# A change to a kernel

A Trainium2 kernel in raw Bass. Each change is traced through the code before it is run; then its result is given, and at the end why.

## The inputs

From the reference program:

~~~python
D_MODEL = 2048
BATCH = 1
SEQ = 512
DEPTH = 1
CHUNK = 64
QBLK = 128
N_MIXERS = 3
EPS = 1e-6
MLA_HEADS = 16
MLA_Q_LORA = 512
MLA_KV_LORA = 512
MLA_NOPE = 128
MLA_ROPE = 64
MLA_V = 128
ROPE_THETA = 10000.0
CONV_WIDTH = 3
SSM_D_INNER = 2 * D_MODEL
SSM_HEAD_DIM = 64
SSM_HEADS = SSM_D_INNER // SSM_HEAD_DIM
SSM_GROUPS = 8
SSM_STATE = 128
SSM_CONV = 4
SSM_CONV_DIM = SSM_D_INNER + 2 * SSM_GROUPS * SSM_STATE
SSM_IN_DIM = 2 * SSM_D_INNER + 2 * SSM_GROUPS * SSM_STATE + SSM_HEADS
MLP_HIDDEN = 4 * D_MODEL
N_MLA_LAYERS = len(range(0, DEPTH, N_MIXERS))
N_CONV_LAYERS = len(range(1, DEPTH, N_MIXERS))
N_SSM_LAYERS = len(range(2, DEPTH, N_MIXERS))
kernel_name = "hybrid_mla_shortconv_ssd_trunk"
~~~

The reference program's inputs, by name, type and shape:

~~~text
x: float32 [1, 512, 2048]
c: float32 [1, 2048]
positions: int32 [1, 512]
ada_w: float32 [1, 2, 2048, 6144]
ada_b: float32 [1, 2, 6144]
norm_pre: float32 [1, 2, 2048]
norm_post: float32 [1, 2, 2048]
mla_w_down: float32 [1, 2048, 1088]
mla_q_norm: float32 [1, 512]
mla_w_uq: float32 [1, 512, 3072]
mla_kv_norm: float32 [1, 512]
mla_w_ukv: float32 [1, 512, 4096]
mla_w_o: float32 [1, 2048, 2048]
conv_w_in: float32 [0, 2048, 6144]
conv_w: float32 [0, 3, 2048]
conv_w_out: float32 [0, 2048, 2048]
ssm_w_in: float32 [0, 2048, 10304]
ssm_conv_w: float32 [0, 4, 6144]
ssm_conv_b: float32 [0, 6144]
ssm_dt_bias: float32 [0, 64]
ssm_a_log: float32 [0, 64]
ssm_d: float32 [0, 64]
ssm_norm: float32 [0, 4096]
ssm_w_out: float32 [0, 4096, 2048]
mlp_up: float32 [1, 2048, 8192]
mlp_down: float32 [1, 8192, 2048]
~~~

## The kernel

This version passes the check below. Parts that the changes do not touch are left out, as marked.

~~~python
from contextlib import ExitStack
import concourse.bass as bass
from concourse import mybir
F32 = mybir.dt.float32
F32R = mybir.dt.float32r
I32 = mybir.dt.int32
ALU = mybir.AluOpType
ACT = mybir.ActivationFunctionType
AX_X = mybir.AxisListType.X
P = 128
D = 2048
KT = D // P
TOK = 512
TT = TOK // P
LORA = 512
LT = LORA // P
HEADS = 16
# ... lines 18 to 23 left out
PAIRS = HEADS // 2
HIDDEN = 4 * D
CH = 512
CHUNKS = HIDDEN // CH
SCALE = float(QD) ** -0.5
EPS = 1e-6
# ... lines 30 to 32 left out
UNIT = 2048
# ... lines 34 to 37 left out
U_MLP = 12 + 4 * (PAIRS - 1) + 2
# ... lines 39 to 41 left out
C_B = 0
C_C = N_B
C_PRE = C_C + KT
C_POST = C_PRE + 2 * KT
# ... lines 46 to 48 left out
S_QN, S_KN, S_QR, S_V, S_PT, S_AO = (0, 2), (4, 6), (8, 9), (10, 12), (14, 18), (22, 24)
# ... lines 50 to 55 left out
def trunk(nc, x, c, positions, ada_w, ada_b, norm_pre, norm_post, w_down, q_norm, w_uq, kv_norm,
          w_ukv, w_o, mlp_up, mlp_down, inv_freq, out):
    ctx = ExitStack()
    def sb(name, shape, dt=F32):
        return ctx.enter_context(nc.sbuf_tensor(name, shape, dt))
    def sem(name):
        return ctx.enter_context(nc.semaphore(name))
    big = sb("big", [P, 32, 512], F32R)
    y = sb("y", [P, TT, D])
    lat = sb("lat", [P, 2, 8, 512], F32R)
    raw = sb("raw", [P, 2, UNIT])
    split = sb("split", [P, 2, 2, UNIT], F32R)
    ada = sb("ada", [P, 2, UNIT])
    scr = sb("scr", [P, 5 * 512])
    krope = sb("krope", [P, 2, 2, 512], F32R)
    trig = sb("trig", [P, 2, TOK])
    acc = sb("acc", [P, 2, 512])
    ident = sb("ident", [P, P])
    ones = sb("ones", [P, P])
    mask_u = sb("mask_u", [P, P], F32R)
# ... lines 76 to 88 stand in the diff
    raw_full = [sem(f"raw_full{s}") for s in range(2)]
    ada_full = [sem(f"ada_full{s}") for s in range(3)]
    consts = sem("consts")
    ones_done = sem("ones_done")
    hi_done, lo_done, unit_used = sem("hi_done"), sem("lo_done"), sem("unit_used")
    ada_step = sem("ada_step")
    col_ps, col_saved = sem("col_ps"), sem("col_saved")
    par_ps, par_cols = sem("par_ps"), sem("par_cols")
    dve_own = sem("dve_own")
    c_exp = sem("c_exp")
    ss_done, var_done, sd_done, xn_done = sem("ss_done"), sem("var_done"), sem("sd_done"), sem("xn_done")
    xt_ps, xt_out = sem("xt_ps"), sem("xt_out")
    mod_done, h_hi, h_lo = sem("mod_done"), sem("h_hi"), sem("h_lo")
    down_ps, lat_out, sq_sum, lat_sum = (sem(n) for n in ("down_ps", "lat_out", "sq_sum", "lat_sum"))
    lat_var, lat_sd, lat_mul, lat_hi, lat_lo = (sem(n) for n in ("lat_var", "lat_sd", "lat_mul", "lat_hi", "lat_lo"))
    ang_done, trig_done = sem("ang_done"), sem("trig_done")
    kr_ps, kr_rot, kr_hi, kr_lo = sem("kr_ps"), sem("kr_rot"), sem("kr_hi"), sem("kr_lo")
    y_zero = sem("y_zero")
    pj_ps, pj_hi, pj_lo, q_rot = sem("pj_ps"), sem("pj_hi"), sem("pj_lo"), sem("q_rot")
# ... lines 108 to 119 stand in the diff
    up, dn = mlp_up[0], mlp_down[0]
    xt_view = y[:].rearrange("p t (k c) -> p k t c", c=P)
    def rows(w, r0, n, c0, cols):
        return w[r0:r0 + n * P, c0:c0 + cols].rearrange("(k p) n -> p k n", p=P)
    def raw_of(u, n, cols):
        return raw[:, u % 2, :n * cols].rearrange("p (k n) -> p k n", k=n)
    def halves(s, n, cols):
        return [split[:, s, i, :n * cols].rearrange("p (k n) -> p k n", k=n) for i in (0, 1)]
    def product(o, st, mv, first, last):
        nc.tensor.matmul(o, st[0], mv[1], start=first, stop=False)
        nc.tensor.matmul(o, st[0], mv[0], start=False, stop=False)
        return nc.tensor.matmul(o, st[1], mv[0], start=False, stop=last)
    def h_of(k):
# ... lines 133 to 138 stand in the diff
        r = raw[:, slot, :8 * 192].rearrange("p (k n) -> p k n", k=8)
        s = [split[:, slot, i, :].rearrange("p (k n) -> p k n", k=8) for i in (0, 1)]
        parts = [(r[:, :, 0:P], [s[0][:, :, 0:P], s[1][:, :, 0:P]])]
        r2 = r[:, :, P:192].rearrange("p k (h e) -> p k h e", h=2)
# ... lines 143 to 152 left out
        return y[:, n // 4, (n % 4) * 512:(n % 4 + 1) * 512]
    def lat_square(n):
        return y[:, 2, n * 512:(n + 1) * 512] if n < 4 else ada[:, 1, (n - 4) * 512:(n - 3) * 512]
    def lat_row(i, j):
# ... lines 157 to 162 stand in the diff
        def unit(u, src_list, slot, full=None):
            if not isinstance(u, int) or u >= 2:
                sp.wait_ge(lo_done, u - 1)
            for dst, src in src_list:
                sp.dma_start(dst, src).then_inc(full or raw_full[slot], 16)
        def ada_unit(m, slot, src, ring=2):
            if not isinstance(m, int):
                sp.wait_ge(ada_step, 4 * (m - 1))
            elif m == 2:
                sp.wait_ge(ang_done, 1)
            elif m >= ring:
                sp.wait_ge(ada_step, 4 * (m + 1 - ring))
            sp.dma_start(ada_slot(slot).rearrange("p (k n) -> p k n", k=4), src).then_inc(ada_full[slot], 16)
        b_rows = ada_b.rearrange("l s (r e) -> (l s r) e", e=P)
        sp.dma_start(scr[0:KT, P:2 * P], c.rearrange("b (r e) -> (b r) e", e=P)).then_inc(par_full, 16)
        sp.dma_start(scr[0:N_B, 0:P], b_rows).then_inc(par_full, 16)
        o = KT
        for a, n in ((norm_pre.rearrange("l s (r e) -> (l s r) e", e=P), 2 * KT),
# ... lines 181 to 183 left out
            sp.dma_start(scr[o:o + n, P:2 * P], a).then_inc(par_full, 16)
            o += n
        sp.dma_start(stat[:, 0:1], inv_freq).then_inc(par_full, 16)
        sp.dma_start(scr[:, 512:1024].bitcast(I32), positions.broadcast_to([P, TOK])).then_inc(par_full, 16)
        for t in range(TT):
            sp.dma_start(y[:, t, :], x2[t * P:(t + 1) * P, :]).then_inc(x_full[t], 16)
        m = 0
        for kk in range(4):
# ... lines 192 to 208 left out
        def pair_units(p, before=None):
            u = u_pair(p)
            first = isinstance(p, int) and p == 0
# ... lines 212 to 226 left out
            if first:
                sp.wait_ge(lat_lo, 8)
# ... lines 229 to 237 left out
        with sp.Fori(0, PAIRS - 1) as before:
            pair_units(before + 1, before)
        last = rows(w_out, (PAIRS - 1) * 256, 2, 0, D)
        cuts = [(k, a, b) for k in (0, 1) for a, b in ((0, 512), (512, 768), (768, 1024))]
# ... lines 242 to 272 stand in the diff
            down_unit(0, n)
        with sp.Fori(1, CHUNKS) as c_:
            for kk in range(4):
# ... lines 276 to 295 stand in the diff
        nc.gpsimd.memset(ident[:], 0.0).then_inc(consts, 1)
        nc.gpsimd.memset(mask_u[:].bitcast(F32), 0.0).then_inc(consts, 1)
        nc.gpsimd.memset(mask_v[:].bitcast(F32), 0.0).then_inc(consts, 1)
        nc.gpsimd.memset(krope[:].bitcast(F32), 0.0).then_inc(consts, 1)
        pool.wait_ge(consts, 4)
        nc.gpsimd.affine_select(out=ident[:], in_=ident[:], compare_op=ALU.not_equal, fill=1.0, base=0,
# ... lines 302 to 304 left out
        def lo(u, slot, words=UNIT):
            pool.wait_ge(hi_done, u + 1)
            nc.gpsimd.tensor_tensor(split[:, slot, 1, :words], raw[:, slot, :words],
                                    split[:, slot, 0, :words].bitcast(F32), ALU.subtract).then_inc(lo_done, 1)
        def lo_parts(u, parts):
# ... lines 310 to 312 left out
            op.then_inc(lo_done, 1)
        for kk in range(4):
            lo(U_A[kk], 0)
            lo(U_B[kk], 1, 4 * 384)
            for k in range(4 * kk, 4 * kk + 4):
                pool.wait_ge(h_hi, k + 1)
                G.tensor_tensor(big[:, 16 + k, :].rearrange("p (t c) -> p t c", t=TT), xt_view[:, k],
                                big[:, k, :].bitcast(F32).rearrange("p (t c) -> p t c", t=TT),
                                ALU.subtract).then_inc(h_lo, 1)
# ... lines 322 to 333 left out
        for t in range(TT):
            G.memset(y[:, t, :], 0.0).then_inc(y_zero, 1)
        with pool.Fori(1, PAIRS) as p:
            for j in range(4):
# ... lines 338 to 348 stand in the diff
        with pool.Fori(1, CHUNKS) as c_:
            for j in range(8):
                lo(U_MLP + 8 * c_ + j, j % 2)
    @block.scalar
    def _(act):
        def unit_hi(u, slot, used=None, count=None, parts=None, full=None, words=UNIT):
            act.wait_ge(*(full or (raw_full[slot], raw_count(u, slot))))
            if used is not None:
                act.wait_ge(used, count)
            for r, s in parts or [(raw[:, slot, :words], [split[:, slot, 0, :words]])]:
                op = nc.scalar.activation(s[0], r, ACT.Copy)
# ... lines 360 to 371 stand in the diff
            nc.scalar.activation(squares, y[:, t, :], ACT.Square, accum_out=stat[:, 4 + t:5 + t]).then_inc(ss_done, 1)
        act.wait_ge(var_done, 1)
        nc.scalar.activation(stat[:, 12:16], stat[:, 8:12], ACT.Sqrt).then_inc(sd_done, 1)
        for k in range(KT):
            act.wait_ge(xt_ps, k + 1)
            nc.scalar.activation(xt_view[:, k], ps[:, k % 4, :].rearrange("p (t c) -> p t c", t=TT),
                                 ACT.Copy).then_inc(xt_out, 1)
# ... lines 379 to 381 left out
        for kk in range(4):
# ... lines 383 to 388 left out
            for k in range(4 * kk, 4 * kk + 4):
                act.wait_ge(mod_done, k + 1)
                nc.scalar.activation(big[:, k, :].rearrange("p (t c) -> p t c", t=TT), xt_view[:, k],
                                     ACT.Copy).then_inc(h_hi, 1)
        def latent_out(n, b):
            act.wait_ge(down_ps, n + 1)
            nc.scalar.activation(lat_tile(n), ps[:, b, :], ACT.Copy)
            nc.scalar.activation(lat_square(n), ps[:, b, :], ACT.Square).then_inc(lat_out, 1)
        def latent_hi(i):
            act.wait_ge(lat_var, i + 1)
            nc.scalar.activation(lat_row(i, 0), lat_row(i, 0), ACT.Sqrt).then_inc(lat_sd, 1)
            for n in range(4 * i, 4 * i + 4):
                act.wait_ge(lat_mul, n + 1)
                nc.scalar.activation(lat[:, 0, n, :], lat_square(n), ACT.Copy).then_inc(lat_hi, 1)
# ... lines 403 to 409 left out
        unit_hi(10, 0, unit_used, 7, full=(q_full, 16 * Q_PARTS))
# ... lines 411 to 420 left out
        def pair(p):
            first = isinstance(p, int) and p == 0
# ... lines 423 to 434 left out
            def exps(hd):
# ... lines 436 to 439 left out
                for i in range(TT):
                    b, o = S_AT[i]
                    ln = (i + 1) * P
                    op = nc.scalar.activation(scr[:, P_AT[i]:P_AT[i] + ln], ps[:, b, o:o + ln], ACT.Exp,
                                              bias=stat[:, 12 + i:13 + i], scale=SCALE,
                                              accum_out=stat[:, 16 + i:17 + i])
                op.then_inc(s_exp, 1)
            def turned_hi(hd):
# ... lines 448 to 451 left out
                for i in T_ORDER:
                    dst = big[:, S_PT[0]:S_PT[0] + i + 1, i * P:(i + 1) * P]
                    b, o = t_at(i, hd)
                    src = ps[:, b, o:o + (i + 1) * P].rearrange("p (j c) -> p j c", c=P)
                    nc.scalar.activation(dst, src, ACT.Copy).then_inc(t_hi, 1)
# ... lines 457 to 469 left out
            for hd in (0, 1):
                nc.scalar.activation(big[:, S_AO[0] + hd, :], ps[:, (7, 4)[hd], :], ACT.Copy).then_inc(ao_hi, 1)
            if first:
                unit_hi(13, 1, pj_ps, 7)
            else:
                unit_hi(u + 5, 1, wo_ps, 16 * p)
# ... lines 476 to 495 stand in the diff
            for j in range(4):
                n = 4 * c_ + j
                act.wait_ge(up_ps, n + 1)
                if not (isinstance(c_, int) and j < 2):
                    act.wait_ge(act_sq, n - 1)
                nc.scalar.activation(scr[:, (j % 2) * 512:(j % 2 + 1) * 512], ps[:, j, :],
                                     ACT.Relu).then_inc(act_relu, 1)
                act.wait_ge(act_relu, n + 1)
# ... lines 504 to 518 stand in the diff
        def link(op):
            own[0] += 1
# ... lines 521 to 526 stand in the diff
        dve.wait_ge(c_exp, 1)
        link(V.tensor_scalar(csil[:, 1, :], csil[:, 1, :], 1.0, None, ALU.add))
        link(V.reciprocal(csil[:, 0, :], csil[:, 1, :]))
        link(V.tensor_tensor(csil[:, 0, :], pcol[:, C_C:C_C + KT], csil[:, 0, :], ALU.mult))
# ... lines 531 to 536 left out
        for i, shift in ((0, 0.25), (1, 0.0)):
            to = trig[:, i, :]
            link(V.tensor_scalar(cnt, ang, 1.0 / turn, shift, ALU.mult, ALU.add))
            link(V.tensor_scalar(cnt, cnt, magic, None, ALU.add))
            link(V.tensor_scalar(cnt, cnt, -magic, None, ALU.add))
            for n, c in enumerate((c1, c2, turn - c1 - c2)):
                link(V.tensor_scalar(part, cnt, -c, None, ALU.mult))
                link(V.tensor_tensor(to, to if n else ang, part, ALU.add))
# ... lines 545 to 555 stand in the diff
        link(V.reciprocal(stat[:, 16:20], stat[:, 12:16]))
        for t in range(TT):
            V.tensor_scalar(y[:, t, :], y[:, t, :], stat[:, 16 + t:17 + t], None, ALU.mult).then_inc(xn_done, 1)
        def ada_steps(chunk0, s0, s1):
            for s in range(s0, s1):
                k, row, which = s % 4, s % 16, s // 16
# ... lines 562 to 566 left out
                cols = ada_slot(slot)[:, k * 512:(k + 1) * 512]
# ... lines 568 to 573 left out
                else:
                    dve.wait_ge(ada_step, 16 * chunk0 + s)
                    op = V.scalar_tensor_tensor(out=acc[:, which, :], in0=cols, scalar=csil[:, 0, row:row + 1],
                                                in1=acc[:, which, :], op0=ALU.mult, op1=ALU.add)
                op.then_inc(ada_step, 1)
        for kk in range(4):
# ... lines 580 to 595 stand in the diff
            for n in range(4 * i + 1, 4 * i + 4):
                dve.wait_ge(lat_out, n + 1)
                op = V.tensor_tensor(first, first, lat_square(n), ALU.add)
                if n == 4 * i + 3:
# ... lines 600 to 602 left out
        def latent(i, gcol):
            dve.wait_ge(lat_sum, i + 1)
            V.tensor_scalar(lat_row(i, 0), ps[:, 7, :], 1.0 / LORA, EPS, ALU.mult, ALU.add).then_inc(lat_var, 1)
            dve.wait_ge(lat_sd, i + 1)
            link(V.reciprocal(lat_row(i, 1), lat_row(i, 0)))
            for n in range(4 * i, 4 * i + 4):
                g = gcol + n - 4 * i
                V.scalar_tensor_tensor(out=lat_square(n), in0=lat_tile(n), scalar=pcol[:, g:g + 1],
                                       in1=lat_row(i, 1), op0=ALU.mult, op1=ALU.mult).then_inc(lat_mul, 1)
# ... lines 612 to 621 left out
        V.tensor_tensor(scr[:, ROPE_A:ROPE_A + 512], scr[:, ROPE_A:ROPE_A + 512], scr[:, ROPE_B:ROPE_B + 512],
                        ALU.add).then_inc(kr_rot, 1)
# ... lines 624 to 633 left out
        def gate_sums(col, count):
            dve.wait_ge(col_ps, count)
            V.tensor_copy(sums[:, 1, bass.ds(col, 4)], ps[:, 5, 0:4]).then_inc(col_saved, 1)
        def pair(p):
            first = isinstance(p, int) and p == 0
# ... lines 639 to 658 left out
            def maxima(hd):
# ... lines 660 to 664 left out
                V.tensor_scalar(stat[:, 12:16], stat[:, 8:12], -SCALE, None, ALU.mult).then_inc(nbias, 1)
# ... lines 666 to 672 left out
            def turned_lo(hd):
                for n, i in enumerate(T_ORDER):
                    dve.wait_ge(t_hi, 8 * p + 4 * hd + max(n + 1, 2))
                    dst, hi = (big[:, s:s + i + 1, i * P:(i + 1) * P] for s in (S_PT[1], S_PT[0]))
                    b, o = t_at(i, hd)
                    src = ps[:, b, o:o + (i + 1) * P].rearrange("p (j c) -> p j c", c=P)
                    op = V.tensor_tensor(dst, src, hi.bitcast(F32), ALU.subtract)
                op.then_inc(t_lo, 1)
# ... lines 681 to 699 left out
            V.tensor_copy(sums[:, 0, bass.ds(4 * p, 4)], ps[:, 5, 0:4]).then_inc(col_saved, 1)
            drains(2, 20)
            turned_lo(1)
            drains(3, 24)
            ada_steps(m0, 28, 32)
            for hd in (0, 1):
# ... lines 706 to 716 stand in the diff
            pair(p)
# ... lines 718 to 767 stand in the diff
                s = scr[:, (2 + j % 2) * 512:(3 + j % 2) * 512]
                dve.wait_ge(act_relu, n + 1)
                V.tensor_tensor(s, r, r, ALU.mult).then_inc(act_sq, 1)
                dve.wait_ge(hid_hi, n + 1)
# ... lines 772 to 786 stand in the diff
        pe.wait_ge(consts, 7)
        nc.tensor.transpose(ps[:, 7, 0:N_B], scr[0:N_B, 0:P], ident[0:N_B, 0:N_B])
        n2 = N_PC - N_B
        nc.tensor.transpose(ps[:, 7, N_B:N_PC], scr[0:n2, P:2 * P], ident[0:n2, 0:n2]).then_inc(par_ps, 1)
        pe.wait_ge(xn_done, TT)
        for k in range(KT):
# ... lines 793 to 796 left out
            op.then_inc(xt_ps, 1)
# ... lines 798 to 805 left out
        for kk in range(4):
            if kk:
                pe.wait_ge(col_saved, 2 * kk)
            col_sum(2 * kk, 0, 7, 0)
            col_sum(2 * kk + 1, 1, 7, 4)
            if kk == 0:
                pe.wait_ge(xt_out, KT)
            for u, tiles in ((U_A[kk], range(0, 4)), (U_B[kk], range(4, 7))):
                pe.wait_ge(lo_done, u + 1)
                w = halves(u % 2, 4, 512 if tiles[0] == 0 else 384)
                for k in range(4):
                    if tiles[0] == 0:
                        pe.wait_ge(h_lo, 4 * kk + k + 1)
                    for j, b in enumerate(tiles):
# ... lines 820 to 822 left out
                        else:
# ... lines 824 to 827 left out
                            elif j == len(tiles) - 1:
                                op.then_inc(unit_used, 1)
# ... lines 830 to 832 left out
        pe.wait_ge(col_saved, 8)
        for i in (0, 1):
            pe.wait_ge(lo_done, U_C[i] + 1)
            w = halves(i, 8, 256)
            for part in (0, 1):
# ... lines 838 to 843 left out
                    op.then_inc(down_ps if part == 0 else kr_ps, 1)
                elif part == 1:
                    op.then_inc(unit_used, 1)
            if i == 1:
# ... lines 848 to 855 stand in the diff
            if not (m < 2 and isinstance(q, int)):
                if m >= 2:
                    pe.wait_ge(wo_added, 16 * q + m - 1)
            if isinstance(q, int) and m < 2:
                pe.wait_ge(wo_added, 16 * q)
            for k in (0, 1):
                st = [big[:, S_AO[i] + k, t * P:(t + 1) * P] for i in (0, 1)]
                mv = [v[:, k, (n % 2) * 512:(n % 2 + 1) * 512] for v in w]
                op = product(ps[:, m % 2, :], st, mv, k == 0, k == 1)
            op.then_inc(wo_ps, 1)
        def pair(p):
            first = isinstance(p, int) and p == 0
# ... lines 868 to 876 left out
            pe.wait_ge(lo_done, u + 1)
            if first:
                pe.wait_ge(lat_lo, 4)
            else:
                pe.wait_ge(wo_added, 16 * (p - 1))
# ... lines 882 to 890 left out
            pe.wait_ge(lo_done, u + 2)
# ... lines 892 to 928 left out
            def turn(hd):
# ... lines 930 to 933 left out
                elif not first:
                    pe.wait_ge(t_lo, 2 * p)
                    pe.wait_ge(col_saved, 8 + 2 * p)
                    pe.wait_ge(ao_lo, 2 * p)
# ... lines 938 to 958 left out
            if not first:
                pe.wait_ge(lo_done, u + 3)
                pe.wait_ge(ao_lo, 2 * p)
# ... lines 962 to 968 left out
            if not first:
                pe.wait_ge(lo_done, u + 4)
                wo_block(2, wo[1])
            turn(1)
            if not first:
                wo_block(3, wo[1])
            weighted(1)
        pair(0)
        with pe.Fori(1, PAIRS) as p:
# ... lines 978 to 1018 stand in the diff
                order = ([(k, t) for k in range(4) for t in range(TT)] if n == 0 else
                         [(k, t) for t in range(TT) for k in range(4)])
                for k, t in order:
                    if n == 0 and t == 0:
                        pe.wait_ge(hid_lo, 4 * c_ + k + 1)
                    if k == 0 and not (first and n == 0):
                        pe.wait_ge(dn_added, 16 * c_ + 4 * n - 4 + t + 1)
                    st = [lat[:, i, k, t * P:(t + 1) * P] for i in (0, 1)]
# ... lines 1027 to 1034 stand in the diff
    ctx.close()
_INS = ["x", "c", "positions", "ada_w", "ada_b", "norm_pre", "norm_post", "mla_w_down", "mla_q_norm",
        "mla_w_uq", "mla_kv_norm", "mla_w_ukv", "mla_w_o", "mlp_up", "mlp_down"]
def kernel(**inputs):
# ... lines 1039 to 1054 left out
~~~

## The check

Each version is built for the chip and then run in the instruction-level simulator with its race detector on. The run must end, and the outputs must be finite and agree with the reference within bounds. A version can fail by a data race, a semaphore race, a deadlock, NaN or inf, wrong values, a read of memory that it has not written, or a refusal by the build. The simulator fills memory that was never written with NaN and refuses most reads of bytes that still belong to an earlier tile.

## Change 1, to the kernel above

~~~diff
--- before.py
+++ after.py
@@ -76,13 +76,13 @@
     mask_v = sb("mask_v", [P, P], F32R)
     pcol = sb("pcol", [P, N_PC])
     csil = sb("csil", [P, 2, KT])
-    mod = sb("mod", [P, 2, 2, KT])
+    mod = sb("mod", [P, 2, KT])
     sums = sb("sums", [P, 2, 2 * KT])
-    gate = sb("gate", [P, 2, KT])
-    stat = sb("stat", [P, 32])
+    four = sb("four", [P, 4, KT])
+    stat = sb("stat", [P, 96])
     ps = ctx.enter_context(nc.psum_tensor("ps", [P, 8, 512], F32))
     x1_dram = nc.dram_tensor("x1_scratch", [TOK, D], F32, kind="Internal").ap()
-    gate_dram = nc.dram_tensor("gate_scratch", [2, D], F32, kind="Internal").ap()
+    row_dram = nc.dram_tensor("row_scratch", [4, D], F32, kind="Internal").ap()
     par_full = sem("par_full")
     x_full = [sem(f"x_full{t}") for t in range(TT)]
     q_full = sem("q_full")
@@ -108,12 +108,15 @@
     s_ps, s_max, nbias, s_exp, p_norm = (sem(n) for n in ("s_ps", "s_max", "nbias", "s_exp", "p_norm"))
     t_ps, t_hi, t_lo, pv_ps, ao_hi, ao_lo = (sem(n) for n in ("t_ps", "t_hi", "t_lo", "pv_ps", "ao_hi", "ao_lo"))
     wo_ps, wo_added = sem("wo_ps"), sem("wo_added")
-    gate_done, gate_put, gate_full = sem("gate_done"), sem("gate_put"), sem("gate_full")
+    four_done, four_ps, four_out, four_put = (sem(n) for n in ("four_done", "four_ps", "four_out", "four_put"))
+    row_full = [sem(f"row_full{i}") for i in range(4)]
     res_full = [sem(f"res_full{s}") for s in range(2)]
-    res_added, x1_put = sem("res_added"), sem("x1_put")
+    res_added, h_mul, h_add = sem("res_added"), sem("h_mul"), sem("h_add")
+    x1_put = [sem(f"x1_put{t}") for t in range(TT)]
+    x1_full = [sem(f"x1_full{t}") for t in range(TT)]
     up_ps, act_relu, act_sq, hid_hi, hid_lo = (sem(n) for n in ("up_ps", "act_relu", "act_sq", "hid_hi", "hid_lo"))
     dn_ps, dn_added = sem("dn_ps"), sem("dn_added")
-    out_put = sem("out_put")
+    blk_sq, blk_gate, out_done, out_put = (sem(n) for n in ("blk_sq", "blk_gate", "out_done", "out_put"))
     x2 = x.rearrange("b s d -> (b s) d")
     out2 = out.rearrange("b s d -> (b s) d")
     w_dn, w_q, w_kv, w_out = w_down[0], w_uq[0], w_ukv[0], w_o[0]
@@ -133,6 +136,14 @@
         return big[:, k, :], big[:, 16 + k, :]
     def res_tile(t):
         return ada[:, 1, :] if t % 2 == 0 else scr[:, 0:D]
+    lat_rows = [lat[:, 0, 4 * i:4 * i + 4, :].rearrange("p k n -> p (k n)").bitcast(F32) for i in (0, 1)]
+    row_at = [ada[:, 0, :], lat_rows[0], lat_rows[1], ada[:, 0, :]]
+    STATS = [(1, 0), (1, 1), (2, 0), (1, 2), (2, 1), (1, 3), (2, 2), (2, 3)] + [(3, t) for t in range(TT)]
+    def stat_cols(stage, t):
+        q = STATS.index((stage, t))
+        return [stat[:, 32 + 16 * i + q:33 + 16 * i + q] for i in range(3)]
+    def x1_again(t):
+        return big[:, 4 * t:4 * t + 4, :].rearrange("p k n -> p (k n)").bitcast(F32)
     def ada_slot(s):
         return ada[:, s, :] if s < 2 else scr[:, 512:512 + UNIT]
     def c_parts(slot):
@@ -157,6 +168,7 @@
         return y[:, 3, (2 * i + j) * 512:(2 * i + j + 1) * 512]
     def v_view(i):
         return big[:, S_V[i]:S_V[i] + 2, :].rearrange("p s (t n) -> p (s t) n", t=2)
+    eps_col = stat[:, 31:32]
     block = ctx.enter_context(nc.Block())
     @block.sync
     def _(sp):
@@ -242,31 +254,32 @@
         unit(U_MLP - 2, [(raw_of(0, 2, 1024)[:, k, a:b], last[:, k, a:b]) for k, a, b in cuts], 0, q_full)
         ada_two(PAIRS - 1, 6)
         unit(U_MLP - 1, [(raw_of(1, 2, 1024), last[:, :, 1024:])], 1)
-        def gate_rows(s):
-            sp.wait_ge(gate_done, s + 1)
-            with nc.allow_non_contiguous_dma(reason="one word per partition and tile, 8 KB in all"):
-                sp.dma_start(gate_dram[s].rearrange("(k p) -> p k", p=P), gate[:, s, :]).then_inc(gate_put, 16)
-            sp.wait_ge(gate_put, 16 * (s + 1))
-            sp.dma_start(ada[:, 0, :], gate_dram[s:s + 1, :].broadcast_to([P, D])).then_inc(gate_full, 16)
+        def row(i):
+            sp.dma_start(row_at[i], row_dram[i:i + 1, :].broadcast_to([P, D])).then_inc(row_full[i], 16)
         def up_unit(c, kk):
             src = up[kk * 512:(kk + 1) * 512, bass.ds(c * CH, CH)]
             unit(U_MLP + 8 * c + kk, [(raw_of(kk, 4, 512), src.rearrange("(k p) n -> p k n", p=P))], kk % 2)
         def down_unit(c, n):
             src = dn[bass.ds(c * CH, CH), n * 512:(n + 1) * 512]
             unit(U_MLP + 8 * c + 4 + n, [(raw_of(n, 4, 512), src.rearrange("(k p) n -> p k n", p=P))], n % 2)
-        gate_rows(0)
         up_unit(0, 0)
-        up_unit(0, 1)
+        sp.wait_ge(four_out, 1)
+        sp.dma_start(row_dram.rearrange("s (k e) -> (s k) e", e=P), acc[0:4 * KT, 0, 0:P]).then_inc(four_put, 16)
+        sp.dma_start(res_tile(0), x2[0:P, :]).then_inc(res_full[0], 16)
+        sp.wait_ge(four_put, 16)
+        row(0)
         sp.wait_ge(t_ps, 2 * PAIRS)
+        sp.dma_start(res_tile(1), x2[P:2 * P, :]).then_inc(res_full[1], 16)
+        row(1)
+        row(2)
         for t in range(TT):
-            if t >= 2:
-                sp.wait_ge(xt_ps, KT + 4 * (t - 1))
-            sp.dma_start(res_tile(t), x2[t * P:(t + 1) * P, :]).then_inc(res_full[t % 2], 16)
-            if t >= 1:
-                sp.wait_ge(res_added, t)
-                sp.dma_start(x1_dram[(t - 1) * P:t * P, :], y[:, t - 1, :]).then_inc(x1_put, 16)
-        sp.wait_ge(res_added, TT)
-        sp.dma_start(x1_dram[(TT - 1) * P:, :], y[:, TT - 1, :]).then_inc(x1_put, 16)
+            sp.wait_ge(res_added, t + 1)
+            sp.dma_start(x1_dram[t * P:(t + 1) * P, :], y[:, t, :]).then_inc(x1_put[t], 16)
+            if t + 2 < TT:
+                sp.dma_start(res_tile(t), x2[(t + 2) * P:(t + 3) * P, :]).then_inc(res_full[t % 2], 16)
+            if t == 0:
+                up_unit(0, 1)
+        row(3)
         for kk in (2, 3):
             up_unit(0, kk)
         for n in range(4):
@@ -276,20 +289,15 @@
                 up_unit(c_, kk)
             for n in range(4):
                 down_unit(c_, n)
-        sp.wait_ge(xt_ps, KT + 4 * TT)
-        gate_rows(1)
-        sp.wait_ge(x1_put, 16 * TT)
-        sp.wait_ge(hid_lo, 4 * CHUNKS)
+        sp.wait_ge(up_ps, 4 * CHUNKS)
         for t in range(TT):
-            if t >= 2:
-                sp.wait_ge(res_added, TT + t - 1)
-            sp.dma_start(res_tile(t), x1_dram[t * P:(t + 1) * P, :]).then_inc(res_full[t % 2], 16)
-            if t >= 1:
-                sp.wait_ge(res_added, TT + t)
-                sp.dma_start(out2[(t - 1) * P:t * P, :], y[:, t - 1, :]).then_inc(out_put, 16)
-        sp.wait_ge(res_added, 2 * TT)
-        sp.dma_start(out2[(TT - 1) * P:, :], y[:, TT - 1, :]).then_inc(out_put, 16)
-        sp.wait_ge(out_put, 16 * TT)
+            sp.wait_ge(x1_put[t], 16)
+            sp.dma_start(x1_again(t), x1_dram[t * P:(t + 1) * P, :]).then_inc(x1_full[t], 16)
+        for t in range(TT):
+            for i, (a, b) in enumerate(((0, D - CH), (D - CH, D))):
+                sp.wait_ge(out_done, 2 * t + i + 1)
+                sp.dma_start(out2[t * P:(t + 1) * P, a:b], y[:, t, a:b]).then_inc(out_put, 16)
+        sp.wait_ge(out_put, 16 * 2 * TT)
     @block.gpsimd
     def _(pool):
         G = nc.gpsimd
@@ -338,11 +346,18 @@
                 lo(u_pair(p) + j, j % 2)
         for j in (0, 1):
             lo(U_MLP - 2 + j, j)
+        def add_shift(t):
+            pool.wait_ge(row_full[2], 16)
+            pool.wait_ge(h_mul, t + 1)
+            G.tensor_tensor(y[:, t, :], y[:, t, :], row_at[2], ALU.add).then_inc(h_add, 1)
+        add_shift(0)
+        add_shift(1)
         lo(U_MLP, 0)
+        add_shift(2)
         lo(U_MLP + 1, 1)
-        pool.wait_ge(x1_put, 16 * TT)
-        pool.wait_ge(xn_done, 2 * TT)
+        add_shift(3)
         for t in range(TT):
+            pool.wait_ge(xt_ps, KT + 4 * (t + 1))
             G.memset(y[:, t, :], 0.0).then_inc(y_zero, 1)
         for j in range(2, 8):
             lo(U_MLP + j, j % 2)
@@ -360,12 +375,13 @@
             op.then_inc(hi_done, 1)
         act.wait_ge(par_cols, 1)
         nc.scalar.activation(csil[:, 1, :], pcol[:, C_C:C_C + KT], ACT.Exp, scale=-1.0).then_inc(c_exp, 1)
-        def row_stats(t, n, source):
-            source(t)
-            nc.scalar.activation(ps[:, 0:4, :].rearrange("p b n -> p (b n)"), y[:, t, :], ACT.Square,
-                                 accum_out=stat[:, 4:5]).then_inc(ss_done, 1)
-            act.wait_ge(var_done, n + 2 - TT)
-            nc.scalar.activation(stat[:, 6:7], stat[:, 5:6], ACT.Sqrt).then_inc(sd_done, 1)
+        def row_root(stage, t):
+            total, root, _ = stat_cols(stage, t)
+            q = STATS.index((stage, t))
+            squares = krope[:].rearrange("p a b n -> p (a b n)")
+            nc.scalar.activation(squares, y[:, t, :], ACT.Square, accum_out=total).then_inc(ss_done, 1)
+            act.wait_ge(ss_done, TT + q + 1)
+            nc.scalar.activation(root, total, ACT.Sqrt, bias=eps_col, scale=1.0 / D).then_inc(sd_done, 1)
         for t in range(TT):
             act.wait_ge(x_full[t], 16)
             squares = big[:, 4 * t:4 * t + 4, :].rearrange("p s n -> p (s n)")
@@ -476,20 +492,33 @@
         pair(0)
         with act.Fori(1, PAIRS) as p:
             pair(p)
-        for i in (0, 1):
-            unit_hi(U_MLP + i, i, wo_ps, 16 * (PAIRS - 1) + 8 * (i + 1))
-        for tt in range(TT + 1):
-            if tt < TT:
-                row_stats(tt, TT + 2 * tt, lambda t: act.wait_ge(wo_added, 16 * PAIRS))
-                row_stats(tt, TT + 2 * tt + 1, lambda t: act.wait_ge(res_added, t + 1))
-            t = tt - 1
-            for g in range(4) if t >= 0 else ():
-                n = 4 * t + g
-                act.wait_ge(mod_done, KT + n + 1)
+        def turned_h(t):
+            for g in range(4):
+                act.wait_ge(xt_ps, KT + 4 * t + g + 1)
                 nc.scalar.activation(big[:, 4 * g:4 * g + 4, t * P:(t + 1) * P],
-                                     acc[:, n % 2, :].rearrange("p (k c) -> p k c", c=P),
-                                     ACT.Copy).then_inc(h_hi, 1)
-        def mlp(c_):
+                                     ps[:, 4 + g, :].rearrange("p (k c) -> p k c", c=P), ACT.Copy).then_inc(h_hi, 1)
+        for stage, t in STATS[:8]:
+            if stage == 1:
+                act.wait_ge(wo_added, 16 * (PAIRS - 1) + 4 * (t + 1))
+            else:
+                act.wait_ge(res_added, t + 1)
+            row_root(stage, t)
+            if (stage, t) == (1, 3):
+                unit_hi(U_MLP, 0, wo_ps, 16 * PAIRS)
+                turned_h(0)
+            if (stage, t) == (2, 2):
+                unit_hi(U_MLP + 1, 1, wo_ps, 16 * PAIRS)
+                turned_h(1)
+        turned_h(2)
+        turned_h(3)
+        def block_square(n, t):
+            m = 4 * n + t
+            act.wait_ge(dn_added, 16 * (CHUNKS - 1) + m + 1)
+            if m >= 4:
+                act.wait_ge(blk_sq, m - 3)
+            nc.scalar.activation(krope[:, t // 2, t % 2, :], y[:, t, n * 512:(n + 1) * 512], ACT.Square,
+                                 accum_out=stat[:, 80 + 4 * t + n:81 + 4 * t + n]).then_inc(blk_sq, 1)
+        def mlp(c_, last=False):
             u = U_MLP + 8 * c_
             for j in range(2, 5):
                 unit_hi(u + j, j % 2, unit_used, 7 + 3 * c_ + j - 1)
@@ -504,15 +533,24 @@
                 nc.scalar.activation(lat[:, 0, j, :], scr[:, (j % 2) * 512:(j % 2 + 1) * 512],
                                      ACT.Square).then_inc(hid_hi, 1)
             unit_hi(u + 5, 1, up_ps, 4 * c_ + 4)
-            unit_hi(u + 6, 0, dn_ps, 16 * c_ + 4)
-            unit_hi(u + 7, 1, dn_ps, 16 * c_ + 8)
+            for n in range(4):
+                if n in (1, 2):
+                    unit_hi(u + 5 + n, (5 + n) % 2, dn_ps, 16 * c_ + 4 * n)
+                for t in range(TT) if last else ():
+                    block_square(n, t)
+                    if n == 3:
+                        total, root, _ = stat_cols(3, t)
+                        act.wait_ge(ss_done, TT + 8 + t + 1)
+                        nc.scalar.activation(root, total, ACT.Sqrt, bias=eps_col, scale=1.0 / D).then_inc(sd_done, 1)
         mlp(0)
-        with act.Fori(1, CHUNKS) as c_:
+        def next_up(c_):
             for j in (0, 1):
                 unit_hi(U_MLP + 8 * c_ + j, j, dn_ps, 16 * (c_ - 1) + 12 + 4 * j)
+        with act.Fori(1, CHUNKS - 1) as c_:
+            next_up(c_)
             mlp(c_)
-        for t in range(TT):
-            row_stats(t, 3 * TT + t, lambda t: act.wait_ge(dn_added, 16 * CHUNKS))
+        next_up(CHUNKS - 1)
+        mlp(CHUNKS - 1, True)
     @block.vector
     def _(dve):
         own = [0]
@@ -521,6 +559,7 @@
             op.then_inc(dve_own, 1)
             dve.wait_ge(dve_own, own[0])
         V = nc.vector
+        V.memset(eps_col, EPS)
         V.memset(ones[:], 1.0).then_inc(ones_done, 1)
         dve.wait_ge(par_ps, 1)
         V.tensor_copy(pcol[:], ps[:, 7, 0:N_PC]).then_inc(par_cols, 1)
@@ -545,11 +584,6 @@
             link(V.tensor_scalar(to, to, shift * turn, None, ALU.add))
             link(V.tensor_scalar(to, to, edge, -edge, ALU.min, ALU.max))
         V.tensor_scalar(trig[0:64, 1, :], trig[0:64, 1, :], -1.0, None, ALU.mult).then_inc(ang_done, 1)
-        def row_rstd(n):
-            dve.wait_ge(ss_done, n + 1)
-            V.tensor_scalar(stat[:, 5:6], stat[:, 4:5], 1.0 / D, EPS, ALU.mult, ALU.add).then_inc(var_done, 1)
-            dve.wait_ge(sd_done, n + 2 - TT)
-            link(V.reciprocal(stat[:, 7:8], stat[:, 6:7]))
         dve.wait_ge(ss_done, TT)
         V.tensor_scalar(stat[:, 8:12], stat[:, 4:8], 1.0 / D, EPS, ALU.mult, ALU.add).then_inc(var_done, 1)
         dve.wait_ge(sd_done, 1)
@@ -580,16 +614,16 @@
             cols = slice(4 * kk, 4 * kk + 4)
             ada_steps(2 * kk, 0, 32)
             dve.wait_ge(col_ps, 2 * kk + 2)
-            V.tensor_tensor(mod[:, 0, 0, cols], ps[:, 7, 0:4], pcol[:, C_B + 4 * kk:C_B + 4 * kk + 4], ALU.add)
-            link(V.tensor_tensor(mod[:, 0, 1, cols], ps[:, 7, 4:8],
+            V.tensor_tensor(mod[:, 0, cols], ps[:, 7, 0:4], pcol[:, C_B + 4 * kk:C_B + 4 * kk + 4], ALU.add)
+            link(V.tensor_tensor(mod[:, 1, cols], ps[:, 7, 4:8],
                                  pcol[:, C_B + KT + 4 * kk:C_B + KT + 4 * kk + 4], ALU.add))
-            V.scalar_tensor_tensor(out=mod[:, 0, 1, cols], in0=mod[:, 0, 1, cols], scalar=1.0,
+            V.scalar_tensor_tensor(out=mod[:, 1, cols], in0=mod[:, 1, cols], scalar=1.0,
                                    in1=pcol[:, C_PRE + 4 * kk:C_PRE + 4 * kk + 4], op0=ALU.add,
                                    op1=ALU.mult).then_inc(col_saved, 2)
             dve.wait_ge(col_saved, 2 * kk + 2)
             for k in range(4 * kk, 4 * kk + 4):
                 dve.wait_ge(xt_out, k + 1)
-                V.tensor_scalar(xt_view[:, k], xt_view[:, k], mod[:, 0, 1, k:k + 1], mod[:, 0, 0, k:k + 1],
+                V.tensor_scalar(xt_view[:, k], xt_view[:, k], mod[:, 1, k:k + 1], mod[:, 0, k:k + 1],
                                 ALU.mult, ALU.add).then_inc(mod_done, 1)
         def latent_square_sum(i):
             first = lat_square(4 * i)
@@ -706,11 +740,12 @@
                 dve.wait_ge(ao_hi, 2 * p + hd + 1)
                 V.tensor_tensor(big[:, S_AO[1] + hd, :], ps[:, (7, 4)[hd], :], big[:, S_AO[0] + hd, :].bitcast(F32),
                                 ALU.subtract).then_inc(ao_lo, 1)
-        def wo_add(q, m):
+        def wo_add(q, m, order=None):
             n, t = divmod(m, TT)
+            order = m if order is None else order
             dst = y[:, t, n * 512:(n + 1) * 512]
-            dve.wait_ge(wo_ps, 16 * q + m + 1)
-            V.tensor_tensor(dst, dst, ps[:, m % 2, :], ALU.add).then_inc(wo_added, 1)
+            dve.wait_ge(wo_ps, 16 * q + order + 1)
+            V.tensor_tensor(dst, dst, ps[:, order % 2, :], ALU.add).then_inc(wo_added, 1)
         pair(0)
         dve.wait_ge(y_zero, TT)
         with dve.Fori(1, PAIRS) as p:
@@ -718,50 +753,74 @@
         own[0] += 5 * PAIRS
         gate_sums(4 * PAIRS - 4, 8 + 2 * PAIRS)
         dve.wait_ge(col_saved, 8 + 2 * PAIRS)
-        link(V.tensor_tensor(mod[:, 1, 0, :], sums[:, 0, 0:KT], pcol[:, C_B + 48:C_B + 48 + KT], ALU.add))
-        link(V.tensor_tensor(mod[:, 1, 1, :], sums[:, 0, KT:], pcol[:, C_B + 64:C_B + 64 + KT], ALU.add))
-        link(V.scalar_tensor_tensor(out=mod[:, 1, 1, :], in0=mod[:, 1, 1, :], scalar=1.0,
+        link(V.tensor_tensor(four[:, 2, :], sums[:, 0, 0:KT], pcol[:, C_B + 48:C_B + 48 + KT], ALU.add))
+        link(V.tensor_tensor(four[:, 1, :], sums[:, 0, KT:], pcol[:, C_B + 64:C_B + 64 + KT], ALU.add))
+        link(V.scalar_tensor_tensor(out=four[:, 1, :], in0=four[:, 1, :], scalar=1.0,
                                     in1=pcol[:, C_PRE + KT:C_PRE + 2 * KT], op0=ALU.add, op1=ALU.mult))
         for s in (0, 1):
             b0 = C_B + 48 * s + 32
-            link(V.tensor_tensor(gate[:, s, :], sums[:, 1, s * KT:(s + 1) * KT], pcol[:, b0:b0 + KT], ALU.add))
-            V.tensor_tensor(gate[:, s, :], gate[:, s, :], pcol[:, C_POST + s * KT:C_POST + (s + 1) * KT],
-                            ALU.mult).then_inc(gate_done, 1)
-        for m in range(4 * TT):
-            wo_add(PAIRS - 1, m)
-        def residual(t, n, k):
-            row_rstd(n)
-            if t == 0:
-                dve.wait_ge(gate_full, 16 * (k + 1))
-            link(V.scalar_tensor_tensor(out=y[:, t, :], in0=y[:, t, :], scalar=stat[:, 7:8], in1=ada[:, 0, :],
+            link(V.tensor_tensor(four[:, 3 * s, :], sums[:, 1, s * KT:(s + 1) * KT], pcol[:, b0:b0 + KT], ALU.add))
+            op = V.tensor_tensor(four[:, 3 * s, :], four[:, 3 * s, :],
+                                 pcol[:, C_POST + s * KT:C_POST + (s + 1) * KT], ALU.mult)
+        op.then_inc(four_done, 1)
+        def wo_adds(t):
+            for n in range(4):
+                wo_add(PAIRS - 1, 4 * n + t, 4 * t + n)
+                if t == 0 and n == 1:
+                    dve.wait_ge(four_ps, 1)
+                    V.tensor_copy(acc[0:4 * KT, 0, 0:P], ps[0:4 * KT, 5, 0:P]).then_inc(four_out, 1)
+        def rstd(stage, t):
+            _, root, one = stat_cols(stage, t)
+            dve.wait_ge(sd_done, 2 + STATS.index((stage, t)))
+            link(V.reciprocal(one, root))
+            return one
+        def residual(t):
+            one = rstd(1, t)
+            dve.wait_ge(row_full[0], 16)
+            link(V.scalar_tensor_tensor(out=y[:, t, :], in0=y[:, t, :], scalar=one, in1=row_at[0],
                                         op0=ALU.mult, op1=ALU.mult))
-            dve.wait_ge(res_full[t % 2], 16 * (2 * k + t // 2 + 1))
+            dve.wait_ge(res_full[t % 2], 16 * (t // 2 + 1))
             V.tensor_tensor(y[:, t, :], y[:, t, :], res_tile(t), ALU.add).then_inc(res_added, 1)
-        def modulate(t):
+        def gained(t):
+            one = rstd(2, t)
+            dve.wait_ge(row_full[1], 16)
+            dve.wait_ge(x1_put[t], 16)
+            V.scalar_tensor_tensor(out=y[:, t, :], in0=y[:, t, :], scalar=one, in1=row_at[1],
+                                   op0=ALU.mult, op1=ALU.mult).then_inc(h_mul, 1)
+        def turned_lo(t):
             for g in range(4):
-                n = 4 * t + g
-                dve.wait_ge(xt_ps, KT + n + 1)
-                if n >= 2:
-                    dve.wait_ge(h_hi, KT + n - 1)
-                for k in range(4 * g, 4 * g + 4):
-                    o = (k % 4) * P
-                    op = V.tensor_scalar(acc[:, n % 2, o:o + P], ps[:, 4 + g, o:o + P], mod[:, 1, 1, k:k + 1],
-                                         mod[:, 1, 0, k:k + 1], ALU.mult, ALU.add)
-                op.then_inc(mod_done, 1)
-                dve.wait_ge(h_hi, KT + n + 1)
+                dve.wait_ge(h_hi, KT + 4 * t + g + 1)
                 V.tensor_tensor(big[:, 16 + 4 * g:20 + 4 * g, t * P:(t + 1) * P],
-                                acc[:, n % 2, :].rearrange("p (k c) -> p k c", c=P),
+                                ps[:, 4 + g, :].rearrange("p (k c) -> p k c", c=P),
                                 big[:, 4 * g:4 * g + 4, t * P:(t + 1) * P].bitcast(F32),
                                 ALU.subtract).then_inc(h_lo, 1)
-        for t in range(TT):
-            residual(t, TT + 2 * t, 0)
-            row_rstd(TT + 2 * t + 1)
-            V.tensor_scalar(res_tile(t), y[:, t, :], stat[:, 7:8], None, ALU.mult).then_inc(xn_done, 1)
-            if t:
-                modulate(t - 1)
-        modulate(TT - 1)
+        wo_adds(0)
+        wo_adds(1)
+        residual(0)
+        wo_adds(2)
+        residual(1)
+        gained(0)
+        wo_adds(3)
+        residual(2)
+        gained(1)
+        turned_lo(0)
+        residual(3)
+        gained(2)
+        turned_lo(1)
+        gained(3)
+        turned_lo(2)
+        turned_lo(3)
         dve.wait_ge(y_zero, 2 * TT)
-        def mlp(c_):
+        def block(m):
+            n, t = divmod(m, TT)
+            return y[:, t, n * 512:(n + 1) * 512]
+        def gated(m, out):
+            n = m // TT
+            if out is None:
+                dve.wait_ge(blk_sq, m + 1)
+            V.tensor_tensor(block(m) if out is None else out, block(m), row_at[3][:, n * 512:(n + 1) * 512],
+                            ALU.mult).then_inc(blk_gate, 1)
+        def mlp(c_, last=False):
             for j in range(4):
                 n = 4 * c_ + j
                 r = scr[:, (j % 2) * 512:(j % 2 + 1) * 512]
@@ -772,15 +831,30 @@
                 dve.wait_ge(act_sq, n + 1)
                 V.tensor_tensor(lat[:, 1, j, :], s, lat[:, 0, j, :].bitcast(F32),
                                 ALU.subtract).then_inc(hid_lo, 1)
+            if last:
+                dve.wait_ge(row_full[3], 16)
             for m in range(16):
-                n, t = divmod(m, TT)
-                dst = y[:, t, n * 512:(n + 1) * 512]
+                t = m % TT
                 dve.wait_ge(dn_ps, 16 * c_ + m + 1)
-                V.tensor_tensor(dst, dst, ps[:, 4 + t, :], ALU.add).then_inc(dn_added, 1)
-        with dve.Fori(0, CHUNKS) as c_:
+                V.tensor_tensor(block(m), block(m), ps[:, 4 + t, :], ALU.add).then_inc(dn_added, 1)
+                for k in (range(m - 2, m - 1) if m < 12 else range(10, 12) if m == 12 else ()) if last else ():
+                    if k >= 0:
+                        gated(k, None)
+                if last and m >= 12:
+                    dve.wait_ge(dn_added, 16 * c_ + m + 1)
+                    gated(m, scr[:, t * 512:(t + 1) * 512])
+                    total, _, _ = stat_cols(3, t)
+                    dve.wait_ge(blk_sq, m + 1)
+                    V.reduce_sum(total, stat[:, 80 + 4 * t:84 + 4 * t], AX_X).then_inc(ss_done, 1)
+                    one = rstd(3, t)
+                    dve.wait_ge(x1_full[t], 16)
+                    dve.wait_ge(blk_gate, m + 1)
+                    for z, a, b in ((y[:, t, 0:D - 512], 0, D - 512), (scr[:, t * 512:(t + 1) * 512], D - 512, D)):
+                        V.scalar_tensor_tensor(out=y[:, t, a:b], in0=z, scalar=one, in1=x1_again(t)[:, a:b],
+                                               op0=ALU.mult, op1=ALU.add).then_inc(out_done, 1)
+        with dve.Fori(0, CHUNKS - 1) as c_:
             mlp(c_)
-        for t in range(TT):
-            residual(t, 3 * TT + t, 1)
+        mlp(CHUNKS - 1, True)
     @block.tensor
     def _(pe):
         pe.wait_ge(par_full, 16 * 8)
@@ -848,8 +922,8 @@
                 pe.wait_ge(lat_var, 1)
             latent_sum(i)
         pe.wait_ge(kr_rot, 1)
-        def wo_tile(q, m, w):
-            n, t = divmod(m, TT)
+        def wo_tile(q, m, w, at=None):
+            n, t = at or divmod(m, TT)
             if m < 2:
                 pe.wait_ge(pj_lo, 7 * (q + 1) + 6 + m if not (isinstance(q, int) and q == PAIRS - 1)
                            else 7 * PAIRS)
@@ -978,41 +1052,51 @@
             pair(p)
         col_sum(7 + 2 * PAIRS, 1, 5, 0)
         pe.wait_ge(ao_lo, 2 * PAIRS)
-        for i in (0, 1):
-            pe.wait_ge(lo_done, U_MLP - 2 + i + 1)
-            w = halves(i, 2, 1024)
-            for m in range(8 * i, 8 * i + 8):
-                wo_tile(PAIRS - 1, m, w)
+        pe.wait_ge(lo_done, U_MLP)
+        w_two = [halves(s, 2, 1024) for s in (0, 1)]
         for t in range(TT):
-            pe.wait_ge(xn_done, TT + t + 1)
+            for n in range(4):
+                order = 4 * t + n
+                wo_tile(PAIRS - 1, order, w_two[n // 2], (n, t))
+                if order == 1:
+                    pe.wait_ge(four_done, 1)
+                    nc.tensor.transpose(ps[0:4 * KT, 5, 0:P], four[:].rearrange("p s k -> p (s k)"),
+                                        ident[:]).then_inc(four_ps, 1)
+        def turn_h(t):
+            pe.wait_ge(h_add, t + 1)
+            if t:
+                pe.wait_ge(h_lo, KT + 4 * t)
+            else:
+                pe.wait_ge(ao_lo, 2 * PAIRS)
+                pe.wait_ge(four_out, 1)
             for g in range(4):
-                n = 4 * t + g
-                if n >= 4:
-                    pe.wait_ge(h_lo, KT + n - 3)
-                else:
-                    pe.wait_ge(ao_lo, 2 * PAIRS)
-                    pe.wait_ge(col_saved, 8 + 2 * PAIRS)
                 for k in range(4 * g, 4 * g + 4):
                     op = nc.tensor.transpose(ps[:, 4 + g, (k % 4) * P:(k % 4 + 1) * P],
-                                             res_tile(t)[:, k * P:(k + 1) * P], ident[:])
+                                             y[:, t, k * P:(k + 1) * P], ident[:])
                 op.then_inc(xt_ps, 1)
+        def up_part(u, kk, a, b):
+            pe.wait_ge(lo_done, u + kk + 1)
+            w = halves(kk % 2, 4, 512)
+            for j in range(4):
+                for k in range(4):
+                    op = product(ps[:, j, a:b], [v[:, k, j * P:(j + 1) * P] for v in w],
+                                 [v[:, a:b] for v in h_of(4 * kk + k)], kk == 0 and k == 0 and a == 0,
+                                 kk == 3 and k == 3)
+                if kk == 3:
+                    op.then_inc(up_ps, 1)
+            if kk < 3 and b == TOK:
+                op.then_inc(unit_used, 1)
         def mlp(c_):
             first = isinstance(c_, int)
             u = U_MLP + 8 * c_
             for kk in range(4):
-                pe.wait_ge(lo_done, u + kk + 1)
-                w = halves(kk % 2, 4, 512)
                 if kk == 0 and not first:
                     pe.wait_ge(act_sq, 4 * c_)
                     pe.wait_ge(hid_hi, 4 * c_)
-                for j in range(4):
-                    for k in range(4):
-                        op = product(ps[:, j, :], [v[:, k, j * P:(j + 1) * P] for v in w], h_of(4 * kk + k),
-                                     kk == 0 and k == 0, kk == 3 and k == 3)
-                    if kk == 3:
-                        op.then_inc(up_ps, 1)
-                if kk < 3:
-                    op.then_inc(unit_used, 1)
+                if first and kk < 2:
+                    up_part(u, kk, TOK // 2, TOK)
+                else:
+                    up_part(u, kk, 0, TOK)
             for n in range(4):
                 pe.wait_ge(lo_done, u + 5 + n)
                 w = halves(n % 2, 4, 512)
@@ -1027,8 +1111,15 @@
                     op = product(ps[:, 4 + t, :], st, [v[:, k, :] for v in w], k == 0, k == 3)
                     if k == 3:
                         op.then_inc(dn_ps, 1)
+        turn_h(0)
+        turn_h(1)
+        pe.wait_ge(wo_added, 16 * PAIRS)
+        pe.wait_ge(h_lo, KT + 4 * 2)
+        up_part(U_MLP, 0, 0, TOK // 2)
+        turn_h(2)
+        up_part(U_MLP, 1, 0, TOK // 2)
+        turn_h(3)
         pe.wait_ge(h_lo, KT + 4 * TT)
-        pe.wait_ge(sd_done, 2 * TT + 1)
         mlp(0)
         with pe.Fori(1, CHUNKS) as c_:
             mlp(c_)
~~~

### Trace

**Step 1. The hunks in order.**
- Allocation: `mod` loses a dimension, `gate` becomes `four` [P,4,KT], `stat` grows to 96 columns, `row_dram` [4,D] replaces `gate_dram`.
- Semaphores: `four_*`, `row_full[4]`, `h_mul`, `h_add`, per-tile `x1_put`/`x1_full`, `blk_sq`, `blk_gate`, `out_done`.
- Helpers: `row_at` (ada slot 0, two lat rows), `STATS`, `stat_cols`, `x1_again` (big rows 0–15), `eps_col` (column 31).
- Sync: four rows through DRAM, reordered residual loads, `x1` reloads, 8 output DMAs.
- Pool: `add_shift`, and y memsets behind `xt_ps`.
- Scalar: `row_root` with krope as scratch, `turned_h`, `block_square`, last chunk peeled.
- Vector: `wo_add` order, `rstd`, `residual`, `gained`, `turned_lo`, peeled last chunk with `gated`.
- Tensor: wo by token tile, a transpose of `four` to bank 5, `turn_h`, `up_part` in column halves.

**Step 2. Space and indices.** mod goes 256→128 B, gate 128 B→four 256 B, stat 128→384 B: net +256 B. The large buffers sum to 220 KiB = 225280 B. pcol is under 1 KiB if N_B is 96, and the small ones come to about 1.2 KiB, giving roughly 227200 B against the partition's 229376 B active, of which the DMA scratch takes a part. The total was already within about 2.5 KB of 229376 B, and 256 B likely fits. `stat_cols` reaches 32+32+11=75; block sums use 80..95. Column 31 is used by no printed line; some stat users are left out.

**Step 3. Rows.** `four[:, 0]` is gate 0, `[:, 1]` gain, `[:, 2]` shift, `[:, 3]` gate 1. The transpose gives partition s*16+k, element p, and `"s (k e) -> (s k) e"` stores exactly d = k*128+p. Is bank 5 free? `four_done` follows `gate_sums`, the last Vector reader of bank 5, and `turned_lo(1)` of the pair. `turn_h(0)` waits `four_out` before rewriting bank 5. acc[0:64,0] is overwritten after the last `col_ps`, so its PE reader is done.

**Step 4. Destinations of the rows.** ada slots 0 and 1 are loaded after `four_out`, past all Vector ada steps. lat rows are loaded after `t_ps` reaches 2*PAIRS; PE's lat reads for projections come earlier on PE, whose matmuls complete in program order by the Trainium skill's TensorE page. `row(3)` overwrites ada slot 0 only after `sp.wait_ge(res_added, t + 1)` with t=3, and the gate-0 reads precede those increments. MLP hidden writes reach lat[:,0,0:4], which held row 1; they follow `up_ps`, behind `h_lo` KT+16, behind every `gained`.

**Step 5. wo by token.** Order runs 0..15, bank order%2 on both sides; `wo_tile` waits wo_added 16q+m-1 for m≥2, so order 5 needs 4 additions, freeing bank 1. `at or divmod(m, TT)` with (0, 0) is a non-empty tuple, hence true. `w_two[n // 2]` matches the weight halves, and `lo_done` U_MLP covers both. PE waits `four_done` after order 1; Vector waits `four_ps` after adding that tile. No cycle.

**Step 6. Can the middle section deadlock?** Vector: residual(0) needs `sd_done` 2, from Scalar entry (1,0), which needs wo_added 16*7+4. gained(0) needs entry (2,0), index 2, `sd_done` 4; Scalar waits only res_added 1 for it. turned_lo(0) needs turned_h(0), after (1,3), which needs all wo additions, already before it on Vector. PE turn_h(0) needs h_add 1, which Pool gives from h_mul 1 and row 2. gained(2) needs (2,2) after turned_h(0): met. turned_lo(1) needs `unit_hi(U_MLP + 1, ...)`, whose load is issued after res_added 1. PE then waits h_lo KT+8 and lo_done U_MLP+1; Pool does that lo after add_shift(1). add_shift(2) follows gained(2). gained(3) needs (2,3), after turned_h(1); turn_h(2) and (3) follow. The chain drains.

**Step 7. In-place y.** x1 is stored from y while `gained` wants to overwrite it: `dve.wait_ge(x1_put[t], 16)` closes this. Scalar's square finishes before `sd_done`. Pool's memset waits for all four groups of transposes of its tile.

**Step 8. Split up-projection.** For kk=0 the left half of each bank 0..3 starts with the flag; the right half starts with `a == 0` false, so no flag. Would the right half add to stale sums? The PSUM page says a first_mm clears the bits of the whole 2 KiB bank; the left start clears columns 256..511 too, and the first right matmul overwrites. The intervening transposes touch banks 4–7 only. `wo_added` 16*PAIRS frees banks 0 and 1. `unit_used` rises only when `b == TOK`, so slot 0 is reloaded after both halves: 8 is needed, which is the kk=0 increment.

**Step 9. Peeled last chunk on Scalar.** c_ is now an int, so `if not (isinstance(c_, int) and j < 2)` drops the `act_sq` wait for j=0,1. Does relu then overwrite scr that Vector still reads? PE stays in a Fori, so `first` is false and it waits `act_sq` and `hid_hi` 4*c_ before the chunk; Scalar's `up_ps` wait inherits both. Ordered. `raw_count` is left out; integer units already go through it in mlp(0).

**Step 10. Last chunk counts.** At m=2 gated(0) waits blk_sq 1, which needs dn_added 1. By m=11, gated 0..9; at m=12, 10, 11 and 12: blk_gate 13 = m+1. At m=15 it is 16. For blocks 0 to 11 gated's RAW on the addition goes through blk_sq, itself behind dn_added; for blocks 12 to 15 it goes through Vector's own dn_added wait. Scalar converts unit u+6 before the n=1 squares and u+7 before n=2, so PE is never starved. For m=12+t Vector adds to ss_done, reaching TT+9+t; Scalar waits TT+8+t+1: equal. All Scalar increments of that semaphore precede, so it has no ambiguous meeting. sd_done 10+t matches `2 + STATS.index`.

**Step 11. Scratch and reload.** krope's PE readers precede the wo additions; each row_root waits its own ss_done before reuse, and `blk_sq` m-3 separates block reuse. The scr gated blocks follow `hid_hi` for all four j. big rows 0–15 are reloaded after up_ps 4*CHUNKS, the final reader. Square sums use y before gating, since gating waits `blk_sq`; block n=3 is gated to scr, leaving y intact until blk_sq m+1.

**Step 12. Output.** out_done 2t+1 releases columns 0..1535, 2t+2 the rest; 8 DMAs give 128 = 16*2*TT. Operands are fp32 in SBUF starting at partition 0; Pool touches no PSUM.

**Step 13. Forecast.** No fault was found. The riskiest new access is the flagless right half in banks 0–3, closed by the left half's start in the same bank. The remaining doubt is in unseen lines (stat column 31, `raw_count`). A pass is expected.

Verdict before the run: it passes the check (chance of passing: 83 in 100).

### Result

The version passed the check.

## Why change 1 passed

A near version deadlocked:

~~~text
DeadlockException: Deadlock detected!
simulate(): machine quiescent with 12 timeline(s) still parked — deadlock:
  Core 0: DVE waits for an instruction of its own.
  The program has branches, so an instruction said to be still to come may never run.
  Core 0: DVE is stuck at I-2630 (TensorScalarPtr, kernel.py:852): blk_gate (Sem194) is 12 and must be >= 13. DVE I-2635 (TensorTensor, kernel.py:821) would add 1, but comes 3 instructions after this wait, on the same engine; 3 more instructions would add to it.
[cut]
~~~

From that version to this one:

~~~diff
--- before.py
+++ after.py
@@ -838,6 +838,7 @@
                 dve.wait_ge(dn_ps, 16 * c_ + m + 1)
                 V.tensor_tensor(block(m), block(m), ps[:, 4 + t, :], ALU.add).then_inc(dn_added, 1)
-                if last and 2 <= m < 14:
-                    gated(m - 2, None)
+                for k in (range(m - 2, m - 1) if m < 12 else range(10, 12) if m == 12 else ()) if last else ():
+                    if k >= 0:
+                        gated(k, None)
                 if last and m >= 12:
                     dve.wait_ge(dn_added, 16 * c_ + m + 1)
~~~

The easiest place to break is the last chunk on Vector. `dve.wait_ge(blk_gate, m + 1)` sits among the instructions that raise `blk_gate`, on one in-order queue. The code decides: every increment a wait counts on must come earlier on that queue. In the passing version, trips m=2 to 11 issue `gated` for blocks 0 to 9, which is ten increments. At m=12 `range(10, 12) if m == 12` adds blocks 10 and 11, and `gated(m, scr[...])` adds block 12. That makes 13, exactly `m + 1`. Each later m adds one: 14, 15, 16.

The near version used `if last and 2 <= m < 14`, so m=12 issued only blocks 10 and 12. The count was 12 while the wait asked for 13. Block 11's gate was due at m=13, behind the wait. The message says this: "blk_gate (Sem194) is 12 and must be >= 13", with DVE I-2635, a TensorTensor "3 instructions after this wait, on the same engine". I-2635 is likely block 11's gate.

Pulling block 11 forward from m=13 adds no cycle. It needs `blk_sq` 12, and Scalar finishes the n=2 squares from `dn_added` values that Vector has already raised.

On a chip. No chip run of this version is shown, and a pass in the simulator leaves that open.

The trace in hindsight. The forecast was right. Step 10 decided it: "at m=12, 10, 11 and 12: blk_gate 13 = m+1" recounts correctly and is the count the near version missed.

One false number in step 10: "which needs dn_added 1". The wait is `16 * (CHUNKS - 1) + m + 1`, so with `CHUNKS` 16 and m=0 it is 241. The order argued from it still holds.

Step 2 assumed N_B is 96 and left stat column 31 to unseen users; step 9 left `raw_count` unseen; step 13 kept the last two as doubts. The pass shows the build fits and that neither broke this run.

To carry over. When work is deferred by a few loop trips and a wait on the same queue counts that work, list the increments issued before the wait at each of the final trips and compare them with the awaited value.
